# A change to a kernel

A Trainium2 kernel in Tile for eight cores. Each change is traced through the code before it is run; then its result is given, and at the end why.

## The inputs

From the reference program:

~~~python
D_MODEL = 1024
BATCH = 1
SEQ = 2048
DEPTH = 1
MIX_WIDTH = D_MODEL
SB_WIDTH = D_MODEL // 2
SB_HEADS = 8
SB_HEAD_DIM = SB_WIDTH // SB_HEADS
POOL_WIDTH = MIX_WIDTH - SB_WIDTH
POOL_WINDOWS = (2, 4, 8, 16)
POOL_GROUPS = len(POOL_WINDOWS)
POOL_GROUP_DIM = POOL_WIDTH // POOL_GROUPS
IN_WIDTH = 3 * SB_WIDTH + POOL_WIDTH
D_FF = -(-8 * D_MODEL // (3 * 256)) * 256
Q_BLOCK = 128
N_MOD = 6
EPS = 1e-6
kernel_name = "hybrid_stickbreak_pool_block"
_drawn_inputs = setup_float32
def setup_float32(seed: int = 0) -> dict:
    key = jax.random.key(0)
    ks = jax.random.split(key, 16)
    f32 = jnp.float32
    def nrm(k, shape, fan_in):
        return jax.random.normal(k, shape, f32) * fan_in ** -0.5
    def gain(k):
        return 1.0 + 0.05 * jax.random.normal(k, (DEPTH, D_MODEL), f32)
    return {
        "x": jax.random.normal(ks[0], (BATCH, SEQ, D_MODEL), f32),
        "c": jax.random.normal(ks[1], (BATCH, D_MODEL), f32),
        "w_cond": nrm(ks[2], (DEPTH, D_MODEL, N_MOD * D_MODEL), D_MODEL),
        "b_cond": 0.01 * jax.random.normal(ks[3], (DEPTH, N_MOD * D_MODEL), f32),
        "g_mix_pre": gain(ks[4]),
        "g_mix_post": gain(ks[5]),
        "w_in": nrm(ks[6], (DEPTH, D_MODEL, IN_WIDTH), D_MODEL),
        "w_pool": nrm(ks[7], (DEPTH, POOL_GROUPS, POOL_GROUP_DIM, POOL_GROUP_DIM), POOL_GROUP_DIM),
        "pool_scale": 1.0 + 0.1 * jax.random.normal(ks[8], (DEPTH, POOL_WIDTH), f32),
        "w_out": nrm(ks[9], (DEPTH, MIX_WIDTH, D_MODEL), MIX_WIDTH),
        "g_ffn_pre": gain(ks[10]),
        "g_ffn_post": gain(ks[11]),
        "w_gate": nrm(ks[12], (DEPTH, D_MODEL, D_FF), D_MODEL),
        "w_up": nrm(ks[13], (DEPTH, D_MODEL, D_FF), D_MODEL),
        "w_down": nrm(ks[14], (DEPTH, D_FF, D_MODEL), D_FF),
    }
def setup_float32(seed=0):
    import zlib
    import numpy as np
    out = dict(_drawn_inputs(seed))
    spreads = {}
    factors = {'b_cond': 3.724}
    for name, (base, spread) in spreads.items():
        noise = np.random.default_rng([zlib.crc32(name.encode()), seed]).standard_normal(out[name].shape)
        drawn = base * np.exp(spread * noise) if base else spread * noise
        out[name] = __import__('jax').numpy.asarray(drawn.astype(out[name].dtype))
    for name, factor in factors.items():
        out[name] = (out[name] * factor).astype(out[name].dtype)
    return out
def setup_inputs():
    return {k: jnp.asarray(v).astype(jnp.bfloat16) for k, v in setup_float32(0).items()}
~~~

## The kernel

This version passes the check below.

~~~python
import numpy as np
import ml_dtypes
from concourse import mybir
import concourse.bass as bass
from concourse.masks import make_identity
from concourse.libnrt import PhysicalAddress, get_dma_mask_from_physical, logical_to_physical_core_id
A = mybir.AluOpType
F = mybir.ActivationFunctionType
AX = mybir.AxisListType
BF = mybir.dt.bfloat16
F32 = mybir.dt.float32
EPS = 1e-6
WINS = (2, 4, 8, 16)
NFF = 22
NKT = 8
def input_shard_spec():
    eight = ("core_a", "core_b", "hbm")
    return {"w_cond": (None, eight, None), "c": (None, eight)}
def _bands():
    main = np.zeros((8, 2, 128, 4, 128), np.float32)
    halo = np.zeros((8, 3, 128, 4, 128), np.float32)
    j = np.arange(128)
    for r in range(8):
        for c in range(2):
            t = c * 1024 + r * 128 + j
            for g, win in enumerate(WINS):
                cnt = np.minimum(t + 1, win).astype(np.float32)
                for i in range(128):
                    main[r, c, i, g] = np.where((i <= j) & (i > j - win), 1.0 / cnt, 0.0) - (i == j)
                for p in range(16):
                    row = np.where(p - 16 > j - win, 1.0 / cnt, 0.0)
                    if r > 0:
                        halo[r, c, (r - 1) * 16 + p, g] = row
                    elif c == 1:
                        halo[r, 2, 7 * 16 + p, g] = row
    t = np.concatenate([main, halo], axis=1).transpose(0, 2, 1, 3, 4).reshape(1024, 5 * 512)
    return np.ascontiguousarray(t.astype(ml_dtypes.bfloat16))
def kernel(tc, ins, outs):
    with tc.manual_schedule(engines={mybir.EngineType.PE, mybir.EngineType.Activation, mybir.EngineType.DVE, mybir.EngineType.Pool, mybir.EngineType.SP}):
        _body(tc, ins, outs)
def _body(tc, ins, outs):
    nc = tc.nc
    G = [list(range(8))]
    out = outs[0]
    x = ins["x"]
    w_in = ins["w_in"]
    bands_d = nc.inline_tensor(_bands(), name="bands")
    def ag(dst, src, pat, between=None):
        with tc.collective(replica_groups=G, shared_outs=[dst], sems=1) as cc:
            n = cc.remote_dma_broadcast_einops(dst, src, remote_sem=cc.sems[0], repeat=pat)
            if between is not None:
                between()
            cc.wait_inc(cc.sems[0], n, acquire=[dst])
    def xchg(dst, src, hops=1, **pat):
        with tc.collective(replica_groups=G, shared_outs=[dst], sems=1) as cc:
            n = cc.remote_dma_broadcast_einops(dst, src, remote_sem=cc.sems[0], **pat)
            for _ in range(hops):
                yield
            cc.wait_inc(cc.sems[0], n, acquire=[dst])
    A2A = dict(rearrange="R p S f -> S p R f")
    with tc.sbuf_pool(name="sb", bufs=1) as sb, tc.psum_pool(name="ps", bufs=1) as ps:
        def pd():
            return ps.tile([128, 512], F32, name="d", bufs=2)
        def pg():
            return ps.tile([128, 512], F32, name="g", bufs=2)
        def pz():
            return ps.tile([128, 512], F32, name="z", bufs=2)
        def pt():
            return ps.tile([128, 512], BF, name="t", bufs=1)
        def pat():
            return ps.tile([128, 512], BF, name="avb", tag="av", bufs=1)
        def pa():
            return ps.tile([128, 512], F32, name="av", tag="av", bufs=1)
        regA = sb.tile([128, 22528], BF, name="regA")
        win_t = regA[:, 0:16384].rearrange("p (k f) -> p k f", k=8)
        wc_t = regA[:, 16384:22528]
        wup = regA[:].rearrange("p (k f) -> p k f", k=8)
        wgate_t = sb.tile([128, 22528], BF, name="wgate")
        wgate = wgate_t[:].rearrange("p (k f) -> p k f", k=8)
        wout = sb.tile([128, 8, 1024], BF, name="wout")
        wpool = sb.tile([128, 4, 128], BF, name="wpool")
        xs = sb.tile([128, 2, 1024], BF, name="xs")
        band = sb.tile([128, 5, 4, 128], BF, name="band")
        ident = sb.tile([128, 128], BF, name="ident")
        onesb = sb.tile([128, 128], BF, name="onesb")
        onesf = sb.tile([128, 1], F32, name="onesf")
        nhalf = sb.tile([128, 1], F32, name="nhalf")
        maskb = sb.tile([128, 128], BF, name="maskb")
        ccol = sb.tile([128, 1], BF, name="ccol")
        vrow = sb.tile([128, 128], BF, name="vrow")
        vcol = sb.tile([128, 128], F32, name="vcol")
        rcv = [sb.tile([128, 8, 192], BF, name=f"rcv{c}") for c in range(2)]
        kk = sb.tile([128, 2048], BF, name="kk")
        us = sb.tile([128, 2, 512], BF, name="us")
        hal = sb.tile([128, 2, 512], BF, name="hal")
        scr = sb.tile([128, 1024], F32, name="scr")
        mods = sb.tile([128, 48], F32, name="mods")
        acol = sb.tile([128, 2, 8], F32, name="acol")
        sc = sb.tile([128, 1], BF, name="sc")
        sg0 = sb.tile([128, 1], F32, name="sg0")
        nc.vector.memset(nhalf[:], -0.5)
        nc.scalar.activation(sg0[:], nhalf[:], F.Sigmoid)
        nc.vector.memset(onesb[:], 1.0)
        nc.vector.memset(onesf[:], 1.0)
        nc.vector.memset(vrow[:], 0.0)
        nc.vector.memset(us[:, 0], 0.0)
        make_identity(nc, ident[:])
        wrm = pd()
        def warm(n):
            for _ in range(n):
                nc.tensor.matmul(wrm[:], lhsT=onesb[:], rhs=us[:, 0], start=True, stop=True)
        warm(10)
        nc.sync.dma_start(out=ccol[:], in_=ins["c"][0, :].rearrange("(p o) -> p o", o=1))
        nc.sync.dma_start(out=wc_t[:, 0:1024], in_=ins["w_cond"][0, :, 0:1024])
        nc.sync.dma_start(out=wc_t[:, 1024:2048], in_=ins["w_cond"][0, :, 1024:2048])
        pid = nc.sync.partition_id()
        nc.sync.dma_start(out=xs[:, 0], in_=x[0, bass.ds(pid * 128, 128), :])
        nc.scalar.dma_start(out=vrow[0:48, :], in_=ins["b_cond"][0, :].rearrange("(r f) -> r f", f=128))
        for i, n in enumerate(("g_mix_pre", "g_mix_post", "g_ffn_pre", "g_ffn_post")):
            nc.scalar.dma_start(out=vrow[48 + 8 * i:56 + 8 * i, :], in_=ins[n][0, :].rearrange("(r f) -> r f", f=128))
        nc.scalar.dma_start(out=vrow[80:84, :], in_=ins["pool_scale"][0, :].rearrange("(r f) -> r f", f=128))
        def load_win(k):
            nc.sync.dma_start(out=win_t[:, k, 0:1536], in_=w_in[0, k * 128:(k + 1) * 128, 0:1536])
        load_win(0)
        def ms_tile():
            return sb.tile([128, 1], F32, name="ms", bufs=4)
        def rstd_a(ms):
            t = sb.tile([128, 1], F32, name="rt", bufs=2)
            if len(ms) == 1:
                nc.vector.tensor_scalar(t[:], ms[0], EPS, None, A.add)
            else:
                nc.vector.tensor_scalar(t[:], ms[0], ms[1], EPS, A.add, A.add)
            return t
        def rstd_b(t):
            r = sb.tile([128, 1], F32, name="rr", bufs=2)
            nc.gpsimd.tensor_tensor(r[:], t[:], nhalf[:], A.pow)
            return r
        def transp8(src_bf, alt=False):
            tps = [pt(), ps.tile([128, 512], BF, name="db", tag="d", bufs=2) if alt else pat()]
            for k in range(8):
                nc.tensor.transpose(tps[k // 4][:, (k % 4) * 128:(k % 4 + 1) * 128], src_bf[:, k * 128:(k + 1) * 128], ident[:])
            return tps
        def evac_mod(tps, a, sh):
            hT = sb.tile([128, 8, 128], BF, name="hT", bufs=2)
            for k in range(4):
                nc.scalar.activation(hT[:, k], tps[0][:, k * 128:(k + 1) * 128], F.Identity, bias=sh[:, k:k + 1], scale=a[:, k:k + 1])
                j = k + 4
                nc.vector.tensor_scalar(hT[:, j], tps[1][:, k * 128:(k + 1) * 128], a[:, j:j + 1], sh[:, j:j + 1], A.mult, A.add)
            return hT
        nc.scalar.activation(sg0[:], ccol[:], F.Sigmoid)
        nc.vector.tensor_tensor(sc[:], ccol[:], sg0[:], A.mult)
        def mod_mm(lo, hi, tile):
            for j in range(lo, hi):
                nc.tensor.matmul(tile[:, j - lo:j - lo + 1], lhsT=wc_t[:, j * 128:(j + 1) * 128], rhs=sc[:], start=True, stop=True)
        def mod_fin(lo, hi, mg):
            nc.vector.tensor_reduce(mods[:, lo:hi], mg[:].rearrange("p r f -> p f r"), AX.X, A.add)
            nc.vector.tensor_tensor(mods[:, lo:hi], mods[:, lo:hi], vcol[:, lo:hi], A.add)
        pm = pa()
        mod_mm(0, 16, pm)
        warm(4)
        msa = sb.tile([128, 16], F32, name="msa")
        mga = sb.tile([128, 8, 16], F32, name="mga")
        nc.vector.tensor_copy(msa[:], pm[:, 0:16])
        nc.vector.tensor_copy(win_t[:, 1, 0:1], msa[:, 0:1])
        load_win(1)
        nc.sync.dma_start(out=xs[:, 1], in_=x[0, bass.ds(pid * 128 + 1024, 128), :])
        for k in range(2, 8):
            load_win(k)
        def load_u(k):
            nc.sync.dma_start(out=win_t[:, k, 1536:2048], in_=w_in[0, k * 128:(k + 1) * 128, 1536:2048])
        for k in range(4):
            load_u(k)
        xns = []
        def x_chain(c):
            ms = ms_tile()
            nc.scalar.activation(scr[:], xs[:, c], F.Square, scale=1.0 / 32, accum_out=ms[:])
            r = rstd_b(rstd_a([ms[:]]))
            xn = sb.tile([128, 1024], BF, name="xn", bufs=1)
            nc.vector.tensor_scalar(xn[:], xs[:, c], r[:], None, A.mult)
            xns.append(xn)
        g0 = xchg(mga[:], msa[:], repeat="R p f -> S p R f")
        next(g0)
        x_chain(0)
        for _ in g0:
            pass
        vtb = ps.tile([128, 512], BF, name="vtb", tag="g", bufs=2)
        nc.tensor.transpose(vtb[:, 0:128], vrow[:], ident[:])
        nc.vector.tensor_copy(vcol[:], vtb[:, 0:128])
        tp0 = transp8(xns[0])
        warm(3)
        mod_fin(0, 16, mga)
        nc.vector.scalar_tensor_tensor(acol[:, 0], mods[:, 8:16], 1.0, vcol[:, 48:56], A.add, A.mult)
        hT0 = evac_mod(tp0, acol[:, 0], mods[:, 0:8])
        x_chain(1)
        nc.gpsimd.memset(maskb[:], 0.0)
        nc.gpsimd.affine_select(maskb[:], maskb[:], [[-1, 128]], A.is_gt, -1e30, base=0, channel_multiplier=1)
        nc.gpsimd.memset(kk[64:128, :], 0.0)
        NM = 3
        mbuf = [sb.tile([128, 513], F32, name=f"m{i}") for i in range(NM)]
        pbuf = [sb.tile([128, 513], F32, name=f"P{i}") for i in range(3)]
        for i in range(NM):
            nc.vector.memset(mbuf[i][:, 512:513], 1.0)
        def proj_units(c, hT, mk):
            qp, kp = mk(), mk()
            vp = pg()
            for k in range(8):
                for h in range(8):
                    t = (qp, kp)[h // 4]
                    nc.tensor.matmul(t[:, (h % 4) * 128:(h % 4 + 1) * 128], lhsT=win_t[:, k, h * 128:(h + 1) * 128],
                                     rhs=hT[:, k], start=(k == 0 and h % 4 == 0), stop=(k == 7), skip_group_check=True)
                nc.tensor.matmul(vp[:], lhsT=hT[:, k], rhs=win_t[:, k, 1024:1536], start=(k == 0), stop=(k == 7))
                yield
            snd = sb.tile([128, 8, 192], BF, name="snd", bufs=2)
            sv = snd[:].rearrange("p (a b) f -> p b a f", b=2)
            for b in range(2):
                nc.scalar.copy(sv[0:64, b, :, 0:128], qp[64 * b:64 * b + 64, :].rearrange("p (a t) -> p a t", a=4))
                nc.vector.tensor_copy(sv[64:128, b, :, 0:128], kp[64 * b:64 * b + 64, :].rearrange("p (a t) -> p a t", a=4))
            nc.scalar.copy(snd[:, :, 128:192], vp[:].rearrange("p (h f) -> p h f", h=8))
            if c == 0:
                nc.vector.memset(wc_t[:, 2048:2049], 0.0)
            yield
            yield from xchg(rcv[c][:], snd[:], 2 if c else 1, **A2A)
            nc.vector.tensor_copy(kk[0:64, c * 1024:(c + 1) * 1024].rearrange("p (r t) -> p r t", r=8), rcv[c][64:128, :, 0:128])
            yield
        def u_units(hTs):
            for c in range(2):
                up = pg()
                for k in range(8):
                    nc.tensor.matmul(up[:], lhsT=hTs[c][:, k], rhs=win_t[:, k, 1536:2048], start=(k == 0), stop=(k == 7))
                    if k % 2 == 1:
                        yield
                nc.scalar.copy(us[:, c], up[:])
            yield
            yield from xchg(hal[:], us[112:128, :, :], 1, repeat="R p c f -> S (R p) c f")
            yield
        gg = []
        def mods_b():
            pm = pg()
            mod_mm(16, 48, pm)
            msb = sb.tile([128, 32], F32, name="msb")
            mgb = sb.tile([128, 8, 32], F32, name="mgb")
            nc.vector.tensor_copy(msb[:], pm[:, 0:32])
            yield
            yield from xchg(mgb[:], msb[:], 1, repeat="R p f -> S p R f")
            mod_fin(16, 48, mgb)
            nc.vector.scalar_tensor_tensor(acol[:, 1], mods[:, 32:40], 1.0, vcol[:, 64:72], A.add, A.mult)
            yield
            for i, (mo, go) in enumerate(((16, 56), (40, 72))):
                gc = sb.tile([128, 8], F32, name=f"gc{i}")
                nc.vector.tensor_tensor(gc[:], mods[:, mo:mo + 8], vcol[:, go:go + 8], A.mult)
                g = sb.tile([128, 1024], BF, name=f"gg{i}")
                for h in range(2):
                    gp = pd()
                    for j in range(4):
                        k = h * 4 + j
                        dg = sb.tile([128, 128], BF, name="dg", bufs=4)
                        nc.vector.tensor_scalar(dg[:], ident[:], gc[:, k:k + 1], None, A.mult)
                        nc.tensor.matmul(gp[:, j * 128:(j + 1) * 128], lhsT=onesb[:], rhs=dg[:], start=True, stop=True, skip_group_check=True)
                    yield
                    nc.scalar.copy(g[:, h * 512:(h + 1) * 512], gp[:])
                gg.append(g)
        pieces = []
        for tb in range(16):
            L = (tb + 1) * 128
            top = (L - 1) // 512
            for j in range(top, -1, -1):
                lo, hi = j * 512, min(j * 512 + 512, L)
                pieces.append(dict(tb=tb, lo=lo, n=hi - lo, diag=hi == L, first=j == top, last=j == 0))
        NC0 = sum(p["tb"] < 8 for p in pieces)
        NP = len(pieces)
        avt = {}
        def att_z(q):
            p = pieces[q]
            tb, lo, n = p["tb"], p["lo"], p["n"]
            z = pz()
            nc.tensor.matmul(z[:, 0:n], lhsT=rcv[tb // 8][:, tb % 8, 0:128], rhs=kk[:, lo:lo + n], start=True, stop=not p["diag"], skip_group_check=True)
            if p["diag"]:
                nc.tensor.matmul(z[:, n - 128:n], lhsT=ident[:], rhs=maskb[:], start=False, stop=True, skip_group_check=True)
            nc.scalar.activation(mbuf[q % NM][:, 512 - n:512], z[:, 0:n], F.Sigmoid, scale=-0.125)
        def att_scan(q):
            p = pieces[q]
            n = p["n"]
            m = mbuf[q % NM]
            P = pbuf[q % 3]
            o = 512 - n
            nc.vector.tensor_tensor_scan(P[:, o:513][:, ::-1], m[:, o:513][:, ::-1], onesf[:].to_broadcast([128, n + 1]),
                                         1.0 if p["first"] else pieces[q - 1]["carry"], A.mult, A.mult)
            p["carry"] = P[:, o:o + 1]
        def att_sub(q):
            p = pieces[q]
            n = p["n"]
            P = pbuf[q % 3]
            o = 512 - n
            p["w"] = w = sb.tile([128, 512], BF, name="w", bufs=4)
            eng = nc.vector if q % 6 == 5 and q < NC0 + 8 else nc.gpsimd
            eng.tensor_tensor(w[:, 0:n], P[:, o + 1:513], P[:, o:512], A.subtract)
        def att_T(q):
            p = pieces[q]
            n = p["n"]
            tp = pt()
            for b in range(n // 128):
                nc.tensor.transpose(tp[:, b * 128:(b + 1) * 128], p["w"][:, b * 128:(b + 1) * 128], ident[:])
            p["wT"] = wT = sb.tile([128, 512], BF, name="wT", bufs=3)
            nc.scalar.copy(wT[:, 0:n], tp[:, 0:n])
        def att_av(q):
            p = pieces[q]
            tb, lo, n = p["tb"], p["lo"], p["n"]
            c, i = tb // 8, tb % 8
            if c not in avt:
                avt[c] = pa()
            for b in range(n // 128):
                sblk = lo // 128 + b
                nc.tensor.matmul(avt[c][:, i * 64:(i + 1) * 64], lhsT=p["wT"][:, b * 128:(b + 1) * 128],
                                 rhs=rcv[sblk // 8][:, sblk % 8, 128:192],
                                 start=(p["first"] and b == 0), stop=(p["last"] and b == n // 128 - 1), skip_group_check=True)
        LT, LA = 3, 4
        snd2s = {}
        def att_done(c):
            snd2s[c] = sb.tile([128, 8, 64], BF, name="snd2", bufs=1)
            nc.vector.tensor_copy(snd2s[c][:].rearrange("p i f -> p (i f)"), avt[c][:])
        def att_steps():
            for s in range(NP + LA):
                if s < NP:
                    att_z(s)
                if 0 <= s - 1 < NP:
                    att_scan(s - 1)
                if 0 <= s - 2 < NP:
                    att_sub(s - 2)
                if 0 <= s - LT < NP:
                    att_T(s - LT)
                if 0 <= s - LA < NP:
                    att_av(s - LA)
                    if s - LA == NC0 - 1:
                        att_done(0)
                    if s - LA == NP - 1:
                        att_done(1)
                yield s
        def pool_units(c, mixT):
            pp = pg()
            for g in range(4):
                gs = slice(g * 128, (g + 1) * 128)
                nc.tensor.matmul(pp[:, gs], lhsT=us[:, c, gs], rhs=band[:, c, g], start=True, stop=False, skip_group_check=True)
                if c == 0:
                    nc.tensor.matmul(pp[:, gs], lhsT=hal[:, 0, gs], rhs=band[:, 2, g], start=False, stop=True, skip_group_check=True)
                else:
                    nc.tensor.matmul(pp[:, gs], lhsT=hal[:, 1, gs], rhs=band[:, 3, g], start=False, stop=False, skip_group_check=True)
                    nc.tensor.matmul(pp[:, gs], lhsT=hal[:, 0, gs], rhs=band[:, 4, g], start=False, stop=True, skip_group_check=True)
            pl = sb.tile([128, 512], BF, name="pl", bufs=1)
            nc.vector.tensor_copy(pl[:], pp[:])
            yield
            py = pg()
            for g in range(4):
                gs = slice(g * 128, (g + 1) * 128)
                nc.tensor.matmul(py[:, gs], lhsT=wpool[:, g], rhs=pl[:, gs], start=True, stop=True, skip_group_check=True)
            for g in range(4):
                gs = slice(g * 128, (g + 1) * 128)
                nc.vector.tensor_scalar(mixT[:, 4 + g], py[:, gs], vcol[:, 80 + g:81 + g], None, A.mult)
            yield
        res = {}
        def mixer_units(c):
            mixT = sb.tile([128, 8, 128], BF, name="mixT", bufs=1)
            yield from pool_units(c, mixT)
            yield "mx"
            mx = [pg(), pg()]
            def mm(ks):
                for k in ks:
                    for h in range(2):
                        nc.tensor.matmul(mx[h][:], lhsT=mixT[:, k], rhs=wout[:, k, h * 512:(h + 1) * 512],
                                         start=(k == 4), stop=(k == 3))
            mm((4, 5))
            yield
            mm((6, 7))
            yield "attn"
            rcv2 = sb.tile([128, 8, 64], BF, name="rcv2", bufs=1)
            yield from xchg(rcv2[:], snd2s[c][:], 2, **A2A)
            tp = pt()
            for k in range(4):
                nc.tensor.transpose(tp[:, k * 128:(k + 1) * 128], rcv2[:, 2 * k:2 * k + 2, :].rearrange("p a f -> p (a f)"), ident[:])
            nc.scalar.copy(mixT[:, 0:4].rearrange("p k t -> p (k t)"), tp[:, 0:512])
            yield
            mm((0, 1))
            mm((2, 3))
            yield
            x1 = sb.tile([128, 1024], F32, name=f"x1{c}")
            ms = [ms_tile(), ms_tile()]
            for h in range(2):
                nc.scalar.activation(scr[:, h * 512:(h + 1) * 512], mx[h][:], F.Square, scale=1.0 / 32, accum_out=ms[h][:])
            yield
            ra = rstd_a([ms[0][:], ms[1][:]])
            r = rstd_b(ra)
            yield
            for h in range(2):
                hs = slice(h * 512, (h + 1) * 512)
                nc.vector.scalar_tensor_tensor(x1[:, hs], mx[h][:], r[:], gg[0][:, hs], A.mult, A.mult)
            nc.vector.tensor_tensor(x1[:], x1[:], xs[:, c], A.add)
            yield
            ms2 = ms_tile()
            nc.scalar.activation(scr[:], x1[:], F.Square, scale=1.0 / 32, accum_out=ms2[:])
            yield
            ra = rstd_a([ms2[:]])
            r2 = rstd_b(ra)
            yield
            xn = sb.tile([128, 1024], BF, name="xn", bufs=1)
            nc.vector.tensor_scalar(xn[:], x1[:], r2[:], None, A.mult)
            yield
            res[c] = (x1, xn)
            yield
        def ffn_units(c):
            x1, xn = res[c]
            h2T = evac_mod(transp8(xn, alt=True), acol[:, 1], mods[:, 24:32])
            if c == 1:
                nc.scalar.activation(sg0[:], nhalf[:], F.Silu)
            yield
            hff = sb.tile([128, NFF, 128], BF, name="hff", bufs=1)
            for j in range(NFF // 2):
                gu = pg()
                for k in range(8):
                    for q in range(4):
                        W = wgate if q < 2 else wup
                        f = (2 * j + q % 2) * 128
                        nc.tensor.matmul(gu[:, q * 128:(q + 1) * 128], lhsT=W[:, k, f:f + 128], rhs=h2T[:, k],
                                         start=(k == 0 and q == 0), stop=(k == 7), skip_group_check=True)
                    if k % 2 == 1 and k < 7:
                        yield
                sg = sb.tile([128, 256], F32, name="sg", bufs=2)
                if c == 0:
                    nc.scalar.activation(sg[:], gu[:, 0:256], F.Sigmoid)
                    nc.vector.tensor_tensor(sg[:], sg[:], gu[:, 0:256], A.mult)
                else:
                    nc.scalar.activation(sg[:], gu[:, 0:256], F.Silu)
                nc.vector.tensor_tensor(hff[:, 2 * j:2 * j + 2].rearrange("p a t -> p (a t)"), sg[:], gu[:, 256:512], A.mult)
                yield
            gu_done[0] = 1
            dn = [pd(), pd()]
            for f in range(NFF):
                wd = wd_tiles.pop(0)
                for h in range(2):
                    nc.tensor.matmul(dn[h][:], lhsT=hff[:, f], rhs=wd[:, h * 512:(h + 1) * 512],
                                     start=(f == 0), stop=(f == NFF - 1))
                yield
            ms = [ms_tile(), ms_tile()]
            for h in range(2):
                nc.scalar.activation(scr[:, h * 512:(h + 1) * 512], dn[h][:], F.Square, scale=1.0 / 32, accum_out=ms[h][:])
            yield
            r = rstd_b(rstd_a([ms[0][:], ms[1][:]]))
            yield
            for h in range(2):
                hs = slice(h * 512, (h + 1) * 512)
                nc.vector.scalar_tensor_tensor(scr[:, hs], dn[h][:], r[:], gg[1][:, hs], A.mult, A.mult)
                nc.vector.tensor_tensor(xs[:, c, hs], scr[:, hs], x1[:, hs], A.add)
            yield
        def gather(c):
            ga = wgate_t[:, c * 8192:(c + 1) * 8192].rearrange("p (r f) -> p r f", r=8)
            with tc.collective(replica_groups=G, shared_outs=[ga], sems=2) as cc:
                if c == 0:
                    passed = cc.remote_sem_update_broadcast(cc.sems[1]).ins
                for arm in tc.SwitchCoreId([mybir.EngineType.Pool], n=128):
                    rank = arm.logical % 8
                    base = arm.logical - rank
                    phys = [logical_to_physical_core_id(base + r, arm.node_id_4, trn_type="TRN2") for r in range(8)]
                    masks = [get_dma_mask_from_physical(p, phys[0]) for p in phys]
                    to = PhysicalAddress.from_phys(phys[0], node_id=arm.node_id_4)
                    cc.remote_dma(ga[:, rank], xs[:, c], remote_sem=cc.sems[0], pid=to.pnc, routing_id=to.rid, dma_engine_mask=masks[rank])
                    if rank == 0:
                        cc.wait_inc(cc.sems[0], sum(m.bit_count() for m in masks), acquire=[ga])
                if c == 0:
                    cc.wait_inc(cc.sems[1], passed.remote_sem_inc(), acquire=[ga])
            for h in range(4):
                eng = nc.scalar if h % 2 else nc.sync
                eng.dma_start(out=out[0, c * 1024 + h * 256:c * 1024 + (h + 1) * 256, :].rearrange("(r p) f -> p r f", p=128), in_=ga[:, h * 2:(h + 1) * 2])
        def take(g, n=1):
            v = None
            for _ in range(n):
                try:
                    v = next(g)
                except StopIteration:
                    return "end"
            return v
        def drain(g):
            while take(g) != "end":
                pass
        p0 = proj_units(0, hT0, pd)
        take(p0, 2)
        hT1 = evac_mod(transp8(xns[1]), acol[:, 0], mods[:, 0:8])
        p1 = proj_units(1, hT1, pz)
        take(p0, 2)
        for _ in range(4):
            take(p1)
            take(p0)
        take(p0)
        take(p0)
        take(p1, 4)
        for q in range(8):
            nc.sync.dma_start(out=wc_t[:, 2048 + q * 512:2560 + q * 512], in_=ins["w_cond"][0, :, 2048 + q * 512:2560 + q * 512])
        for k in range(4, 8):
            load_u(k)
        nc.sync.dma_start(out=band[:].rearrange("p a g f -> p (a g f)"), in_=bands_d[bass.ds(pid * 128, 128), :])
        nc.sync.dma_start(out=wpool[:], in_=ins["w_pool"][0].rearrange("g k d -> k g d"))
        for k in range(8):
            for h in range(2):
                nc.sync.dma_start(out=wout[:, k, h * 512:(h + 1) * 512], in_=ins["w_out"][0, k * 128:(k + 1) * 128, h * 512:(h + 1) * 512])
        take(p0)
        take(p1, 2)
        drain(p0)
        wd_tiles = []
        gu_done = [0]
        def ffn_loads():
            for lo in range(0, 2816, 256):
                for W, nm in ((wgate, "w_gate"), (wup, "w_up")):
                    for kq in range(4):
                        nc.sync.dma_start(out=W[:, 2 * kq:2 * kq + 2, lo:lo + 256],
                                          in_=ins[nm][0, kq * 256:(kq + 1) * 256, lo:lo + 256].rearrange("(k p) f -> p k f", p=128))
            for c in range(2):
                for f in range(NFF):
                    wd = sb.tile([128, 1024], BF, name="wd", bufs=6)
                    nc.sync.dma_start(out=wd[:], in_=ins["w_down"][0, f * 128:(f + 1) * 128, :])
                    wd_tiles.append(wd)
        def chain(*gs):
            for g, n in gs:
                while True:
                    v = take(g, n)
                    if v == "end":
                        break
                    yield v
        att = att_steps()
        early = chain((p1, 1), (mods_b(), 1), (u_units([hT0, hT1]), 1))
        m0 = mixer_units(0)
        f0 = None
        stage = 0
        for s in att:
            if stage == 0:
                if take(early) == "end":
                    stage = 1
                    ffn_loads()
                elif s > 4:
                    if take(early) == "end":
                        stage = 1
                        ffn_loads()
            elif stage == 1:
                if take(m0) == "attn":
                    stage = 2
            elif stage == 2:
                if s >= NC0 + LA:
                    if take(m0) == "end":
                        stage = 3
                        f0 = ffn_units(0)
            if stage == 3:
                take(f0, 3)
        m1 = mixer_units(1)
        while True:
            v = take(m1)
            if v == "end":
                break
            if v == "mx":
                while gu_done[0] == 0 and take(f0) != "end":
                    pass
            else:
                take(f0, 2)
        drain(f0)
        f1 = ffn_units(1)
        gu_done[0] = 0
        while gu_done[0] == 0:
            take(f1)
        take(f1, 2)
        gather(0)
        drain(f1)
        gather(1)
~~~

## The check

Each version is built for the chip and then run in the instruction-level simulator with its race detector on. The run must end, and the outputs must be finite and agree with the reference within bounds. A version can fail by a data race, a semaphore race, a deadlock, NaN or inf, wrong values, a read of memory that it has not written, or a refusal by the build. The simulator fills memory that was never written with NaN and refuses most reads of bytes that still belong to an earlier tile. Tile gives a tile its slot at its first write; tiles of one tag take their slots in the order in which the code first writes them, while other ready work may be reordered; a deadlock over slots is found when the kernel is built. The race detector takes semaphore waits and drains, with what follows from them, as order. Queue order serves between TensorE's matmuls and transposes, except in the row-tile case below; on another engine it does not order a compute instruction's write after an earlier compute instruction's read, whatever the distance. It also counts as data races, when nothing orders them, two engines on one PSUM bank and 32-partition quadrant, reads included; two matmuls from different row tiles of one tiling mode into one bank and quadrant; and two Pool instructions in which different Q7 cores both read or both write the same 16 partitions, the cores being counted from each operand's start partition. A wait on an engine's compute instruction covers its earlier compute instructions. Most reads of SBUF or PSUM bytes last written under another tensor's name are refused, padding included.

## Change 1, to the kernel above

~~~diff
--- before.py
+++ after.py
@@ -45,19 +45,17 @@
     x = ins["x"]
     w_in = ins["w_in"]
     bands_d = nc.inline_tensor(_bands(), name="bands")
-    def ag(dst, src, pat, between=None):
-        with tc.collective(replica_groups=G, shared_outs=[dst], sems=1) as cc:
-            n = cc.remote_dma_broadcast_einops(dst, src, remote_sem=cc.sems[0], repeat=pat)
-            if between is not None:
-                between()
-            cc.wait_inc(cc.sems[0], n, acquire=[dst])
-    def xchg(dst, src, hops=1, **pat):
-        with tc.collective(replica_groups=G, shared_outs=[dst], sems=1) as cc:
-            n = cc.remote_dma_broadcast_einops(dst, src, remote_sem=cc.sems[0], **pat)
-            for _ in range(hops):
-                yield
-            cc.wait_inc(cc.sems[0], n, acquire=[dst])
     A2A = dict(rearrange="R p S f -> S p R f")
+    AG = dict(repeat="R p f -> S p R f")
+    HAL = dict(repeat="R p c f -> S (R p) c f")
+    def coll(dsts, srcs, pats):
+        with tc.collective(replica_groups=G, shared_outs=dsts, sems=1) as cc:
+            yield
+            n = 0
+            for d, src, pat in zip(dsts, srcs, pats):
+                n += cc.remote_dma_broadcast_einops(d, src, remote_sem=cc.sems[0], **pat)
+            cc.wait_inc(cc.sems[0], n, acquire=dsts)
+        yield
     with tc.sbuf_pool(name="sb", bufs=1) as sb, tc.psum_pool(name="ps", bufs=1) as ps:
         def pd():
             return ps.tile([128, 512], F32, name="d", bufs=2)
@@ -178,11 +176,15 @@
             xn = sb.tile([128, 1024], BF, name="xn", bufs=1)
             nc.vector.tensor_scalar(xn[:], xs[:, c], r[:], None, A.mult)
             xns.append(xn)
-        g0 = xchg(mga[:], msa[:], repeat="R p f -> S p R f")
+        g0 = coll([mga[:]], [msa[:]], [AG])
+        next(g0)
         next(g0)
         x_chain(0)
         for _ in g0:
             pass
+        e1src = [[None], [None]]
+        e1 = [coll([rcv[c][:]], e1src[c], [A2A]) for c in range(2)]
+        next(e1[0])
         vtb = ps.tile([128, 512], BF, name="vtb", tag="g", bufs=2)
         nc.tensor.transpose(vtb[:, 0:128], vrow[:], ident[:])
         nc.vector.tensor_copy(vcol[:], vtb[:, 0:128])
@@ -218,10 +220,12 @@
             nc.scalar.copy(snd[:, :, 128:192], vp[:].rearrange("p (h f) -> p h f", h=8))
             if c == 0:
                 nc.vector.memset(wc_t[:, 2048:2049], 0.0)
-            yield
-            yield from xchg(rcv[c][:], snd[:], 2 if c else 1, **A2A)
+            e1src[c][0] = snd[:]
+            for _ in e1[c]:
+                pass
+            yield
+        def copy_k(c):
             nc.vector.tensor_copy(kk[0:64, c * 1024:(c + 1) * 1024].rearrange("p (r t) -> p r t", r=8), rcv[c][64:128, :, 0:128])
-            yield
         def u_units(hTs):
             for c in range(2):
                 up = pg()
@@ -231,34 +235,33 @@
                         yield
                 nc.scalar.copy(us[:, c], up[:])
             yield
-            yield from xchg(hal[:], us[112:128, :, :], 1, repeat="R p c f -> S (R p) c f")
-            yield
         gg = []
-        def mods_b():
+        msb = sb.tile([128, 32], F32, name="msb")
+        mgb = sb.tile([128, 8, 32], F32, name="mgb")
+        xb = coll([mgb[:], hal[:]], [msb[:], us[112:128, :, :]], [AG, HAL])
+        def mods_b1():
             pm = pg()
             mod_mm(16, 48, pm)
-            msb = sb.tile([128, 32], F32, name="msb")
-            mgb = sb.tile([128, 8, 32], F32, name="mgb")
             nc.vector.tensor_copy(msb[:], pm[:, 0:32])
-            yield
-            yield from xchg(mgb[:], msb[:], 1, repeat="R p f -> S p R f")
+        def mods_b2():
             mod_fin(16, 48, mgb)
             nc.vector.scalar_tensor_tensor(acol[:, 1], mods[:, 32:40], 1.0, vcol[:, 64:72], A.add, A.mult)
-            yield
+            gcs = []
             for i, (mo, go) in enumerate(((16, 56), (40, 72))):
-                gc = sb.tile([128, 8], F32, name=f"gc{i}")
+                gc = sb.tile([128, 8], BF, name=f"gc{i}")
                 nc.vector.tensor_tensor(gc[:], mods[:, mo:mo + 8], vcol[:, go:go + 8], A.mult)
+                gcs.append(gc)
+            yield
+            for i in range(2):
                 g = sb.tile([128, 1024], BF, name=f"gg{i}")
                 for h in range(2):
                     gp = pd()
                     for j in range(4):
                         k = h * 4 + j
-                        dg = sb.tile([128, 128], BF, name="dg", bufs=4)
-                        nc.vector.tensor_scalar(dg[:], ident[:], gc[:, k:k + 1], None, A.mult)
-                        nc.tensor.matmul(gp[:, j * 128:(j + 1) * 128], lhsT=onesb[:], rhs=dg[:], start=True, stop=True, skip_group_check=True)
-                    yield
+                        nc.tensor.matmul(gp[:, j * 128:(j + 1) * 128], lhsT=gcs[i][:, k:k + 1].to_broadcast([128, 128]), rhs=ident[:], start=True, stop=True, skip_group_check=True)
                     nc.scalar.copy(g[:, h * 512:(h + 1) * 512], gp[:])
                 gg.append(g)
+                yield
         pieces = []
         for tb in range(16):
             L = (tb + 1) * 128
@@ -272,7 +275,7 @@
         def att_z(q):
             p = pieces[q]
             tb, lo, n = p["tb"], p["lo"], p["n"]
-            z = pz()
+            z = pd() if q < 4 else pz()
             nc.tensor.matmul(z[:, 0:n], lhsT=rcv[tb // 8][:, tb % 8, 0:128], rhs=kk[:, lo:lo + n], start=True, stop=not p["diag"], skip_group_check=True)
             if p["diag"]:
                 nc.tensor.matmul(z[:, n - 128:n], lhsT=ident[:], rhs=maskb[:], start=False, stop=True, skip_group_check=True)
@@ -315,9 +318,15 @@
                                  start=(p["first"] and b == 0), stop=(p["last"] and b == n // 128 - 1), skip_group_check=True)
         LT, LA = 3, 4
         snd2s = {}
+        rcv2s = [sb.tile([128, 8, 64], BF, name=f"rcv2{c}") for c in range(2)]
+        e2src = [[None], [None]]
+        e2 = [coll([rcv2s[c][:]], e2src[c], [A2A]) for c in range(2)]
         def att_done(c):
             snd2s[c] = sb.tile([128, 8, 64], BF, name="snd2", bufs=1)
-            nc.vector.tensor_copy(snd2s[c][:].rearrange("p i f -> p (i f)"), avt[c][:])
+            nc.scalar.copy(snd2s[c][:].rearrange("p i f -> p (i f)"), avt[c][:])
+            e2src[c][0] = snd2s[c][:]
+            for _ in e2[c]:
+                pass
         def att_steps():
             for s in range(NP + LA):
                 if s < NP:
@@ -357,11 +366,10 @@
                 nc.vector.tensor_scalar(mixT[:, 4 + g], py[:, gs], vcol[:, 80 + g:81 + g], None, A.mult)
             yield
         res = {}
+        mixTs = [sb.tile([128, 8, 128], BF, name=f"mixT{c}") for c in range(2)]
         def mixer_units(c):
-            mixT = sb.tile([128, 8, 128], BF, name="mixT", bufs=1)
-            yield from pool_units(c, mixT)
-            yield "mx"
-            mx = [pg(), pg()]
+            mixT = mixTs[c]
+            mx = [pg(), pg()] if c == 0 else [pz(), pz()]
             def mm(ks):
                 for k in ks:
                     for h in range(2):
@@ -370,9 +378,7 @@
             mm((4, 5))
             yield
             mm((6, 7))
-            yield "attn"
-            rcv2 = sb.tile([128, 8, 64], BF, name="rcv2", bufs=1)
-            yield from xchg(rcv2[:], snd2s[c][:], 2, **A2A)
+            rcv2 = rcv2s[c]
             tp = pt()
             for k in range(4):
                 nc.tensor.transpose(tp[:, k * 128:(k + 1) * 128], rcv2[:, 2 * k:2 * k + 2, :].rearrange("p a f -> p (a f)"), ident[:])
@@ -443,15 +449,27 @@
                 nc.scalar.activation(scr[:, h * 512:(h + 1) * 512], dn[h][:], F.Square, scale=1.0 / 32, accum_out=ms[h][:])
             yield
             r = rstd_b(rstd_a([ms[0][:], ms[1][:]]))
-            yield
             for h in range(2):
                 hs = slice(h * 512, (h + 1) * 512)
-                nc.vector.scalar_tensor_tensor(scr[:, hs], dn[h][:], r[:], gg[1][:, hs], A.mult, A.mult)
-                nc.vector.tensor_tensor(xs[:, c, hs], scr[:, hs], x1[:, hs], A.add)
-            yield
+                nc.vector.tensor_tensor(scr[:, hs], dn[h][:], gg[1][:, hs], A.mult)
+            yield
+            for q in range(4):
+                qs = slice(q * 256, (q + 1) * 256)
+                nc.vector.scalar_tensor_tensor(xs[:, c, qs], scr[:, qs], r[:], x1[:, qs], A.mult, A.add)
+            yield
+        gat0 = tc.dram_tile([1024, 1024], BF, name="gat0")
         def gather(c):
-            ga = wgate_t[:, c * 8192:(c + 1) * 8192].rearrange("p (r f) -> p r f", r=8)
-            with tc.collective(replica_groups=G, shared_outs=[ga], sems=2) as cc:
+            np_ = 1 if c == 0 else 4
+            if c == 0:
+                dsts = [gat0[:]]
+                dst = lambda i, r: gat0[r * 128:(r + 1) * 128, :]
+            else:
+                ga = wgate_t[:, 0:8192].rearrange("p (i r f) -> p i r f", i=4, r=8)
+                dsts = [ga[:, i] for i in range(4)]
+                dst = lambda i, r: ga[:, i, r]
+            w = 1024 // np_
+            with tc.collective(replica_groups=G, shared_outs=dsts, sems=np_ + 1) as cc:
+                yield
                 if c == 0:
                     passed = cc.remote_sem_update_broadcast(cc.sems[1]).ins
                 for arm in tc.SwitchCoreId([mybir.EngineType.Pool], n=128):
@@ -460,14 +478,22 @@
                     phys = [logical_to_physical_core_id(base + r, arm.node_id_4, trn_type="TRN2") for r in range(8)]
                     masks = [get_dma_mask_from_physical(p, phys[0]) for p in phys]
                     to = PhysicalAddress.from_phys(phys[0], node_id=arm.node_id_4)
-                    cc.remote_dma(ga[:, rank], xs[:, c], remote_sem=cc.sems[0], pid=to.pnc, routing_id=to.rid, dma_engine_mask=masks[rank])
+                    for i in range(np_):
+                        cc.remote_dma(dst(i, rank), xs[:, c, i * w:(i + 1) * w], remote_sem=cc.sems[i], pid=to.pnc, routing_id=to.rid, dma_engine_mask=masks[rank])
                     if rank == 0:
-                        cc.wait_inc(cc.sems[0], sum(m.bit_count() for m in masks), acquire=[ga])
+                        for i in range(np_):
+                            cc.wait_inc(cc.sems[i], sum(m.bit_count() for m in masks), acquire=[dsts[i]])
                 if c == 0:
-                    cc.wait_inc(cc.sems[1], passed.remote_sem_inc(), acquire=[ga])
-            for h in range(4):
-                eng = nc.scalar if h % 2 else nc.sync
-                eng.dma_start(out=out[0, c * 1024 + h * 256:c * 1024 + (h + 1) * 256, :].rearrange("(r p) f -> p r f", p=128), in_=ga[:, h * 2:(h + 1) * 2])
+                    cc.wait_inc(cc.sems[1], passed.remote_sem_inc(), acquire=dsts)
+            if c == 0:
+                with tc.If(pid == 0):
+                    for h in range(4):
+                        nc.sync.dma_start(out=out[0, h * 256:(h + 1) * 256, :], in_=gat0[h * 256:(h + 1) * 256, :])
+            else:
+                for i in range(4):
+                    eng = nc.scalar if i % 2 else nc.sync
+                    eng.dma_start(out=out[0, 1024:2048, i * w:(i + 1) * w].rearrange("(r p) f -> p r f", p=128), in_=ga[:, i])
+            yield
         def take(g, n=1):
             v = None
             for _ in range(n):
@@ -483,25 +509,26 @@
         take(p0, 2)
         hT1 = evac_mod(transp8(xns[1]), acol[:, 0], mods[:, 0:8])
         p1 = proj_units(1, hT1, pz)
+        take(p0, 3)
+        take(p1)
         take(p0, 2)
-        for _ in range(4):
-            take(p1)
-            take(p0)
+        take(p1)
         take(p0)
         take(p0)
+        next(e1[1])
         take(p1, 4)
         for q in range(8):
             nc.sync.dma_start(out=wc_t[:, 2048 + q * 512:2560 + q * 512], in_=ins["w_cond"][0, :, 2048 + q * 512:2560 + q * 512])
         for k in range(4, 8):
             load_u(k)
-        nc.sync.dma_start(out=band[:].rearrange("p a g f -> p (a g f)"), in_=bands_d[bass.ds(pid * 128, 128), :])
+        for q in range(5):
+            nc.sync.dma_start(out=band[:, q].rearrange("p g f -> p (g f)"), in_=bands_d[bass.ds(pid * 128, 128), q * 512:(q + 1) * 512])
         nc.sync.dma_start(out=wpool[:], in_=ins["w_pool"][0].rearrange("g k d -> k g d"))
         for k in range(8):
             for h in range(2):
                 nc.sync.dma_start(out=wout[:, k, h * 512:(h + 1) * 512], in_=ins["w_out"][0, k * 128:(k + 1) * 128, h * 512:(h + 1) * 512])
-        take(p0)
-        take(p1, 2)
         drain(p0)
+        copy_k(0)
         wd_tiles = []
         gu_done = [0]
         def ffn_loads():
@@ -510,58 +537,71 @@
                     for kq in range(4):
                         nc.sync.dma_start(out=W[:, 2 * kq:2 * kq + 2, lo:lo + 256],
                                           in_=ins[nm][0, kq * 256:(kq + 1) * 256, lo:lo + 256].rearrange("(k p) f -> p k f", p=128))
-            for c in range(2):
-                for f in range(NFF):
-                    wd = sb.tile([128, 1024], BF, name="wd", bufs=6)
-                    nc.sync.dma_start(out=wd[:], in_=ins["w_down"][0, f * 128:(f + 1) * 128, :])
-                    wd_tiles.append(wd)
-        def chain(*gs):
-            for g, n in gs:
-                while True:
-                    v = take(g, n)
-                    if v == "end":
-                        break
-                    yield v
-        att = att_steps()
-        early = chain((p1, 1), (mods_b(), 1), (u_units([hT0, hT1]), 1))
+        def down_loads(c):
+            for f in range(NFF):
+                if c == 1 and f < 8:
+                    wd = wout[:, f]
+                else:
+                    wdt = sb.tile([128, 1024], BF, name="wd", bufs=6)
+                    wd = wdt[:]
+                nc.sync.dma_start(out=wd, in_=ins["w_down"][0, f * 128:(f + 1) * 128, :])
+                wd_tiles.append(wd)
+        u = u_units([hT0, hT1])
         m0 = mixer_units(0)
+        mb = None
         f0 = None
-        stage = 0
-        for s in att:
-            if stage == 0:
-                if take(early) == "end":
-                    stage = 1
+        for s in att_steps():
+            if s < 2:
+                take(p1)
+            elif s == 2:
+                drain(p1)
+            elif s == 3:
+                mods_b1()
+            elif s < 9:
+                take(u, 2)
+                if s == 7:
+                    next(xb)
+                if s == 8:
+                    drain(u)
+                    for _ in xb:
+                        pass
                     ffn_loads()
-                elif s > 4:
-                    if take(early) == "end":
-                        stage = 1
-                        ffn_loads()
-            elif stage == 1:
-                if take(m0) == "attn":
-                    stage = 2
-            elif stage == 2:
-                if s >= NC0 + LA:
-                    if take(m0) == "end":
-                        stage = 3
-                        f0 = ffn_units(0)
-            if stage == 3:
-                take(f0, 3)
+                    down_loads(0)
+            elif s == 9:
+                copy_k(1)
+            elif s == 12:
+                mb = mods_b2()
+                take(mb)
+                next(e2[0])
+            elif s == 13:
+                drain(mb)
+            elif s == 14:
+                drain(pool_units(0, mixTs[0]))
+            elif s == 15:
+                drain(pool_units(1, mixTs[1]))
+            elif s >= 18 and f0 is None:
+                if take(m0) == "end":
+                    f0 = ffn_units(0)
+            if s == NP - 2:
+                next(e2[1])
+            if f0 is not None:
+                take(f0, 2)
         m1 = mixer_units(1)
-        while True:
-            v = take(m1)
-            if v == "end":
-                break
-            if v == "mx":
-                while gu_done[0] == 0 and take(f0) != "end":
-                    pass
-            else:
-                take(f0, 2)
+        take(f0, 3)
+        while take(m1) != "end":
+            take(f0, 2)
+        down_loads(1)
         drain(f0)
+        g0 = gather(0)
+        take(g0)
         f1 = ffn_units(1)
+        take(f1, 2)
+        drain(g0)
+        g1 = gather(1)
         gu_done[0] = 0
         while gu_done[0] == 0:
             take(f1)
-        take(f1, 2)
-        gather(0)
+        take(f1, 3)
+        take(g1)
         drain(f1)
-        gather(1)
+        drain(g1)
~~~

### Trace

1. The diff, hunk by hunk.
 - `xchg`/`ag` become `coll(dsts, srcs, pats)`: it opens, yields, sends everything on one semaphore, waits for the sum, yields.
 - Startup: `g0` is advanced twice. `e1` (`rcv[0]`, `rcv[1]`) is created early and `e1[0]` opened.
 - `proj_units` finishes `e1[c]`; `copy_k` is split out.
 - `mods_b` becomes `mods_b1`, `xb` (`mgb` and `hal`) and `mods_b2`; `gc` is bf16 and becomes a broadcast `lhsT`.
 - `att_z` uses tag `d` for q<4. `rcv2s` and `mixTs` are doubled. `att_done` copies on ScalarE and runs `e2[c]`. `mx` uses `z` for c=1.
 - The FFN tail reorders its multiplies.
 - `gather(0)` goes to DRAM `gat0` and stores under `tc.If(pid == 0)`; `gather(1)` goes in four column pieces.
 - The driver loop is rewritten; `down_loads(1)` uses `wout` for f<8; `band` loads in five parts.

2. Does `coll` read its source before it is set? `e1src[c][0] = snd[:]` precedes `for _ in e1[c]`, and `zip` runs only after the first yield resumes. `e2src` follows the same order. `xb` has both APs at creation. Closed by those assignments.

3. Are two collectives ever open together?
 - `g0` ends before `next(e1[0])`.
 - p0 takes run 2, 3, 2, 1, 1 = 9: eight k units, and the ninth runs `snd` and closes `e1[0]`. Only then comes `next(e1[1])`.
 - p1 takes are 1, 1, 4, then two at s=0 and 1, making 8; `drain(p1)` at s=2 closes `e1[1]`.
 - `xb` opens at s=7 and closes at s=8. `e2[0]` opens at s=12.
 - NC0 = 4·1 + 4·2 = 12, and NP = 12 + 12 + 16 = 40. `att_done(0)` falls at s = 11+4 = 15. `next(e2[1])` falls at s=38 and `att_done(1)` at s=43.
 - `gather(0)` drains before `gather(1)` opens. None overlap.

4. Can `xb`'s single semaphore be met early? `n +=` adds both counts and the wait takes the total. The Trainium skill's DMA page warns that an intermediate count says nothing about which transfer landed; here only the full total releases the wait, and both destinations are acquired. `us[:, 1]` is copied in the ninth u unit, reached in `take(u, 2)` at s=8, before the send. `msb` is written at s=3. Closed.

5. Attention data. `copy_k(0)` precedes the loop, so `att_z(0)` has `kk[:, 0:128]` and `rcv[0]`. q=12 is tb=8, lo=1024; it is traced at s=12, after `copy_k(1)` at s=9. The upper half of `kk` was memset. Nothing is read early.

6. PSUM slots; all eight banks are taken (d2, g2, z2, t1, av1).
 - p1 holds both `z` slots until s=2, and `att_z(0..3)` use `d`, freed when p0 was evacuated. `att_z(4)` gets `z` after p1's copies.
 - `g`: vp1 ends at s=2, `pm` comes at s=3, `up` twice in s=4..8, pool tiles at s=14 and 15, m0's pair from s=18.
 - m0 has ten yields, so takes s=18..28 end it, and f0's `gu` follows only after m0 releases the pair.
 - m1's `mx` pair in `z` starts after the last `att_z(39)`.
 - f0's `dn` pair takes `d`, which m1 does not use.
 - `avt[1]` is first written at s=16, after `att_done(0)`.
 No cyclic hold appears.

7. The broadcast stationary operand: `gcs[i][:, k:k+1].to_broadcast([128, 128])` against `ident` gives out[m,n] = Σp gc[p]·I[p,n] = gc[n], for every m. Step 0 lies along the free dimension only, so the partition rule is kept. The TensorE page's FWL column-step range includes 0. The old `dg` rounded the same value to bf16, so values are equal.

8. SBUF per partition, each tile rounded up to 32 bytes.
 - regA and wgate 90112; wout 16384; wpool 1024; xs 4096; band 5120; subtotal 116736.
 - Small constants, vrow, vcol 1632; rcv 6144; kk 4096; us, hal 4096; scr 4096; subtotal 136800.
 - mods, acol, sc, sg0 and the ms/rt/rr columns 576; hT 4096; msa, mga 576; xn 2048; m and P buffers 12480; snd 6144; msb, mgb 1152; subtotal 163872.
 - gc 64; gg 4096; w 4096; wT 3072; snd2 1024; pl 1024; mixT 4096; rcv2 2048; x1 8192; hff 5632; sg 2048; wd 12288; total 211552.
 The limit by the SBUF page is 224−16 = about 208 KiB, so about 1,200 bytes remain. `gat0` is DRAM. It fits, narrowly.

9. Mixer. `pool_units(0)` at s=14 reads `hal` (s=8), and `band` and `wpool`, traced before the loop. `band[:, q]` takes columns q·512, matching the (8,128,5,4,128) layout of `_bands`. m0's second take (s=19) reads `rcv2s[0]`, waited for at s=15. `gg[0]` exists from s=13. Start at k=4, stop at k=3 is unchanged.

10. Weight stream. `down_loads(0)` supplies 22 entries and f0 pops 22. `down_loads(1)` is traced after m1's last `wout` matmul, so the DMA into `wout[:, f]` has a tracked earlier reader to wait for. f1 pops `wout[:, 0..7]`, then 14 `wd` tiles over six slots. Loads behind a full pool wait for f1's matmuls, which need nothing from later SP work. Closed.

11. FFN tail: `scr = dn·gg`, then `xs = scr·r + x1`, algebraically the old result; one PSUM input per instruction. The ScalarE Square writes of `scr` come earlier under the same tile, so the overwrite is ordered.

12. `gather(0)`. Each rank's rows go to `gat0[r*128:(r+1)*128, :]`; rank 0 waits for the sum of masks on `cc.sems[0]`, and all wait for `cc.sems[1]`. With np_=1, `np_ + 1` = 2 semaphores, so indices are distinct. Only core 0 receives data, and only `pid == 0` reads `gat0`, so no unwritten DRAM is read elsewhere. The register comes from `nc.sync.partition_id()` and the body holds only `nc.sync` DMAs. The If sits in SP order behind the stalled `wd` loads; would that hang? f1's PE work would have to stand behind the If, and the body gives PE no instruction. How the builder forms the If, and whether a DRAM tile serves as a shared output, are not printed. The debugging page does mention a remote DMA into HBM, in the condition of its transpose hang.

13. `gather(1)`. It opens after `gu_done`, so every local read of `wgate` precedes the ready point. Each `ga[:, i, rank]` is 256 columns; 4·8·256 = 8192. Semaphores 0..3 each have one wait of the full mask sum, and index 4 is unused. The output slice `i*w:(i+1)*w` matches `xs[:, c, i*w:...]`. No two collectives share this region now.

14. Weighing. No step ends in a failure. The riskiest new access is core 0's read of `gat0` inside the If; `cc.wait_inc(cc.sems[i], ..., acquire=[dsts[i]])` in the rank 0 arm closes it. The remaining doubts are the builder's treatment of the If and the DRAM destination, and the margin of about 1,200 bytes. The forecast is a pass.

Verdict before the run: it passes the check (chance of passing: 75 in 100).

### Result

The version passed the check.

## Why change 1 passed

A near version deadlocked:

~~~text
concourse.bass_interp.DeadlockException: Deadlock detected!
Tile z_470 (needed by I-471, InstMatmult from kernel.py::279) is waiting for a slot of tag 'z' (without tag= or offset=, a tile's tag is its name) of pool 'ps' (bufs=2); all of that tag's slots are held by z_340, z_341.
If the tiles on a line above must be live at the same time, raise bufs= for their tag or give some of them another tag.
Core 0, ins I-472, InstMatmult from kernel.py::281 deadlocked waiting for instruction I-471, InstMatmult from kernel.py::279 to start in instruction I-472
[cut]
~~~

From that version to this one:

~~~diff
--- before.py
+++ after.py
@@ -276,5 +276,5 @@
             p = pieces[q]
             tb, lo, n = p["tb"], p["lo"], p["n"]
-            z = pz()
+            z = pd() if q < 4 else pz()
             nc.tensor.matmul(z[:, 0:n], lhsT=rcv[tb // 8][:, tb % 8, 0:128], rhs=kk[:, lo:lo + n], start=True, stop=not p["diag"], skip_group_check=True)
             if p["diag"]:
@@ -487,6 +487,7 @@
                     cc.wait_inc(cc.sems[1], passed.remote_sem_inc(), acquire=dsts)
             if c == 0:
-                for h in range(4):
-                    nc.scalar.dma_start(out=out[0, h * 256:(h + 1) * 256, :], in_=gat0[h * 256:(h + 1) * 256, :])
+                with tc.If(pid == 0):
+                    for h in range(4):
+                        nc.sync.dma_start(out=out[0, h * 256:(h + 1) * 256, :], in_=gat0[h * 256:(h + 1) * 256, :])
             else:
                 for i in range(4):
@@ -598,5 +599,8 @@
         drain(g0)
         g1 = gather(1)
-        take(f1, 30)
+        gu_done[0] = 0
+        while gu_done[0] == 0:
+            take(f1)
+        take(f1, 3)
         take(g1)
         drain(f1)
~~~

The change could most easily have broken in the two `z` slots at the start of attention. `p1 = proj_units(1, hT1, pz)` holds both for its `qp` and `kp` until its copies into `snd`. The earlier kernel took `p1` 4+4+2 = 10 times before the loop, and the ninth take makes those copies, so a plain `z = pz()` was safe there. The new driver takes `p1` only 1+1+4 = 6 times. Takes 7 and 8 follow `att_z(0)` and `att_z(1)`, and `drain(p1)` follows `att_z(2)`. So three score tiles are written in the code before the copies that free `z`.

`z = pd() if q < 4 else pz()` sends them to tag `d`, freed by the copies of p0's ninth take. `att_z(4)` comes after the drain and finds `z` free.

The near version had `z = pz()`. Its message says that `z_470`, needed by I-471, waits while `z_340` and `z_341` hold both slots. By the diff's line numbers, 279 and 281 are the two matmuls of `att_z`, so `z_470` is a score tile. The holders bear adjacent numbers, as `qp, kp = mk(), mk()` makes them, and p1's pair are the only `z` tiles made before the first score tile. The other two hunks touch only the end of the kernel and no `z` tile. The remaining projection matmuls come later in TensorE's order, and the copies need them, so the wait closes on itself. The rule is from the message: a tile waits for a slot of its own tag, and `z` has two.

On a chip. No chip run of this version is shown, and a pass in the simulator leaves that open.

The trace in hindsight. The forecast was right. Step 6 decided it: "p1 holds both `z` slots until s=2, and `att_z(0..3)` use `d`" is the real protection, and the counts of step 3 behind it hold: 6 takes before the loop, then 2, then the drain. It did not say that only q = 0, 1 and 2 are written in the code before the copies that free `z`.



Step 12 left open how the builder forms the If and whether a DRAM tile serves as a shared output; the pass shows that this build and simulator accept both. Step 8's total of 211552 bytes recounts correctly, and the build found room.

To carry over. When a change starts a consumer's loop before its producer has been fully drained, count the producer's takes by hand and check that, where the producer holds all the slots of its PSUM tag under `manual_schedule`, no other tile of that tag is first written before the copies that free them.
